# A change to a kernel

A Trainium2 kernel in Tile. Each change is traced through the code before it is run; then its result is given, and at the end why.

## The inputs

From the reference program:

~~~python
D_MODEL = 1024
BATCH = 1
SEQ = 128
DEPTH = 2
DEC_BATCH = 1
DEC_SEQ = 1024
PAST_LEN = 128
GRID_W = 64
D_MIX = 2 * D_MODEL
N_MIXERS = 4
D_BRANCH = D_MIX // N_MIXERS
HEAD_DIM = 64
N_HEADS = D_BRANCH // HEAD_DIM
N_DIR = 2
CHUNK = 64
CONV_W = 4
CONV_PAD = ((CONV_W - 1) // 2, CONV_W // 2)
LRU_C = 8.0
LORA_W = 64
LORA_A = 64
ROPE_BASE = 100.0
EPS = 1e-6
P_MLSTM = 5 * D_BRANCH + 4 * N_HEADS
P_LRU = 2 * D_BRANCH
P_RET = 4 * D_BRANCH
RWKV_SHIFT = 3 * D_BRANCH + LORA_W + LORA_A
P_RWKV = RWKV_SHIFT + D_BRANCH
P_IN = P_MLSTM + P_LRU + P_RET + P_RWKV
SPLITS = [P_MLSTM, P_MLSTM + P_LRU, P_MLSTM + P_LRU + P_RET]
kernel_name = 'hybrid_parallel_heads_diffusion_step'
~~~

The reference program's inputs, by name, type and shape:

~~~text
x_prompt: float32 [1, 128, 1024]
x_sample: float32 [1, 1024, 1024]
c: float32 [1, 1024]
state_mlstm_c: float32 [1, 2, 2, 8, 64, 64]
state_mlstm_n: float32 [1, 2, 2, 8, 64]
state_mlstm_m: float32 [1, 2, 2, 8]
state_lru_h: float32 [1, 2, 2, 512]
state_ret_r: float32 [1, 2, 2, 8, 64, 64]
state_rwkv_s: float32 [1, 2, 2, 8, 64, 64]
c_ctx: float32 [1024]
norm_g: float32 [2, 1024]
w_mod: float32 [2, 1024, 3072]
b_mod: float32 [2, 3072]
w_in: float32 [2, 1024, 7840]
w_out: float32 [2, 2048, 1024]
mlstm_gate_b: float32 [2, 32]
lru_conv_w: float32 [2, 4, 512]
lru_conv_b: float32 [2, 512]
lru_gate_w: float32 [2, 2, 2, 8, 64, 64]
lru_gate_b: float32 [2, 2, 2, 512]
lru_lambda: float32 [2, 2, 512]
ret_theta: float32 [2, 2, 8]
rwkv_mu: float32 [2, 1664]
rwkv_w0: float32 [2, 2, 512]
rwkv_w2: float32 [2, 2, 64, 512]
rwkv_a0: float32 [2, 2, 512]
rwkv_a2: float32 [2, 2, 64, 512]
rwkv_kk: float32 [2, 512]
rwkv_ka: float32 [2, 512]
rwkv_rk: float32 [2, 512]
final_g: float32 [1024]
~~~

## The kernel

This version passes the check below. Parts that the changes do not touch are left out, as marked.

~~~python
import numpy as np
from contextlib import ExitStack
import concourse.bass as bass
import concourse.bacc as _bacc
import concourse.tile as _tile
from concourse import mybir
from concourse.bass_utils import run_bass_kernel_spmd
F32 = mybir.dt.float32
F32R = mybir.dt.float32r
ACT = mybir.ActivationFunctionType
ALU = mybir.AluOpType
AXX = mybir.AxisListType.X
PSUM = bass.MemoryType.PSUM
DRAM = bass.MemoryType.DRAM
MUL, ADD, SUB, MAX, MIN = ALU.mult, ALU.add, ALU.subtract, ALU.max, ALU.min
D = 1024
KT = 8
NPT = 128
NST = 1024
T = NPT + NST
CH3 = 384
# ... lines 22 to 25 left out
class B:
# ... lines 27 to 29 left out
        self.st = ExitStack()
        self.anchors = None
    def pool(self, name, bufs=1, space=None, **kw):
        if space is not None:
            kw["space"] = space
        return self.st.enter_context(self.tc.tile_pool(name=name, bufs=bufs, **kw))
    def tt(self, e, out, a, b, op):
        return e.tensor_tensor(out=out, in0=a, in1=b, op=op)
    def stt(self, e, out, a, sc, b, op0, op1):
        assert e is self.v
        return e.scalar_tensor_tensor(out=out, in0=a, scalar=sc, in1=b, op0=op0, op1=op1)
    def ts(self, e, out, a, s1, op0, s2=None, op1=None):
        if s2 is None:
            return e.tensor_scalar(out=out, in0=a, scalar1=s1, scalar2=None, op0=op0)
        return e.tensor_scalar(out=out, in0=a, scalar1=s1, scalar2=s2, op0=op0, op1=op1)
    def act(self, out, a, f, scale=1.0, bias=0.0):
        return self.a.activation(out=out, in_=a, func=f, scale=scale, bias=bias)
    def mm(self, out, l, r, start=True, stop=True):
        i = self.t.matmul(out, l, r, start=start, stop=stop)
        if self.anchors is not None:
            self.anchors.append(i)
        return i
    def dma(self, out, in_):
        return self.s.dma_start(out=out, in_=in_)
# ... lines 54 to 74 left out
    def rw_shift(self, q, u, s, grid):
        mu, omu = self.rc["mu"][:, q:q + 1], self.rdc["omu"][:, q:q + 1]
        self.act(s, u, ACT.Identity, scale=omu)
        if not grid:
            for pp, k in self.parts(q, 832):
                so, ui = (s[pp, 1:], u[pp, :-1]) if k == 0 else (s[pp, :-1], u[pp, 1:])
                self.stt(self.v, so, ui, mu[pp], so, MUL, ADD)
            return
        for pp, k in self.parts(q, 416):
            if k < 2:
                sv, uv = (x[pp].rearrange("p (r w) -> p r w", w=64) for x in (s, u))
                so, ui = (sv[:, :, 1:64], uv[:, :, 0:63]) if k == 0 else (sv[:, :, 0:63], uv[:, :, 1:64])
            else:
                so, ui = (s[pp, 64:], u[pp, :-64]) if k == 2 else (s[pp, :-64], u[pp, 64:])
            self.stt(self.v, so, ui, mu[pp], so, MUL, ADD)
    def pst(self, tag="a"):
        return self.rps.tile([128, 512], F32, tag=tag, name=tag, bufs=2 if tag == "a" else 1)
    def rw_layer(self, l, col):
        self.rc = col
        rl = self.rl
        d = self.rdc = {}
        def newc(n, w):
            d[n] = rl.tile([128, w], F32, name="rwc_" + n)
            return d[n]
        self.ts(self.v, newc("omu", 13), col["mu"], -1.0, MUL, 1.0, ADD)
        self.ts(self.v, newc("w0h", 8), col["w0"], 0.5, MUL)
        self.ts(self.v, newc("a0h", 8), col["a0"], 0.5, MUL)
        self.ts(self.v, newc("ka2", 4), col["ka"], 0.5, MUL)
        self.ts(self.v, newc("ka1", 4), col["ka"], -0.5, MUL, 1.0, ADD)
        self.lw = rl.tile([128, 2, 512], F32, name="lora_w")
        self.dma(self.lw, self.i["rwkv_lora"][l])
        self.lx = rl.tile([128, T], F32, name="lora_x")
        for grid, s in ((False, slice(0, NPT)), (True, slice(NPT, T))):
            u = self.rt.tile([128, NST], F32, tag="ld", name="lu")[:, :s.stop - s.start]
            self.dma(u, self.uc("lwla", 0)[:, s])
            self.rw_shift(12, u, self.lx[:, s], grid)
        self.act(self.lx[0:64], self.lx[0:64], ACT.Tanh)
    def headsum(self, out_fn, src, n):
        for o in range(0, n, 512):
            ps = self.pst()
            self.mm(ps, self.c["bones"], src[:, o:o + 512])
            out_fn(ps, slice(o, o + 512))
    def rw_all(self, l):
        units = [(0, 0), (0, 1), (None, 0)] + [(p, su) for p in (1, 2, 3) for su in range(2)]
        for p in range(4):
            self.yc(3, p)
        P, S = {}, {}
        self.anchors = []
        def prepare(n):
            p, su = units[n]
            S[n] = {"f": self.rw_prep(P[p], "f", 8 * su), "b": self.rw_prep(P[p], "b", 0 if p is None else 8 - 8 * su)}
            for dn in "fb":
                self.rw_scores(dn, S[n][dn])
            with self.tc.high_priority(offset=HP2):
                self.rw_solve(S[n])
            for dn in "fb":
                self.rw_tokens(P[p], dn, S[n][dn])
            if n + 1 < len(units) and units[n + 1][0] != p:
                P[units[n + 1][0]] = self.rw_block(l, units[n + 1][0])
        P[0] = self.rw_block(l, 0)
        prepare(0)
        prepare(1)
# ... lines 137 to 142 stand in the diff
                prepare(n + 2)
            if n + 1 < len(units):
                with self.tc.high_priority(offset=HP2):
                    self.rw_mid(S[n + 1])
            if su or p is None:
                self.rw_final(l, P.pop(p))
    def rw_block(self, l, p):
        c, col = self.c, self.rc
        rp, rt = self.rp, self.rt
        grid = p is not None
        W = NST if grid else 4 * NPT
        segs = [(p, slice(0, NST))] if grid else [(q, slice(NPT * q, NPT * q + NPT)) for q in range(4)]
        src = slice(NPT, T) if grid else slice(0, NPT)
        X = dict(p=p, W=W, segs=segs, src=src)
        ld = lambda tag, name: rt.tile([128, NST], F32, tag=tag, name=name)[:, :W]
        for j, n in enumerate("rkv"):
            u = ld("ld", "u_" + n)
            X[n] = rp.tile([128, NST], F32, tag="s_" + n, name="s_" + n)[:, :W]
            for q, s in segs:
                self.dma(u[:, s], self.uc("rw_" + n, q)[:, src])
                self.rw_shift(4 * j + q, u[:, s], X[n][:, s], grid)
        r, k, v = X["r"], X["k"], X["v"]
        kk = X["kk"] = rp.tile([128, NST], F32, tag="kk", name="kk")[:, :W]
        for q, s in segs:
            self.ts(self.v, kk[:, s], k[:, s], col["kk"][:, q:q + 1], MUL)
        sq = ld("ld", "sq")
        self.act(sq, kk, ACT.Square)
        rn = ld("ld2", "rn")
        self.headsum(lambda ps, s: self.ts(self.v, rn[:, s], ps, 1e-24, MAX), sq, W)
        self.act(rn, rn, ACT.Ln)
        self.act(rn, rn, ACT.Exp, scale=-0.5)
        self.tt(self.g, kk, kk, rn, MUL)
        X["bo"] = self.dr.tile([128, NST], F32, tag="bo", name="bo")[:, :W]
        rk = ld("ld", "rk")
        for q, s in segs:
            self.stt(self.v, rk[:, s], r[:, s], col["rk"][:, q:q + 1], k[:, s], MUL, MUL)
        bs = ld("ld2", "bs")
        self.headsum(lambda ps, s: self.tt(self.v, bs[:, s], ps, v[:, s], MUL), rk, W)
# ... lines 181 to 208 stand in the diff
        di = "fb".index(dn)
        ch = lambda x: x.rearrange("p (c t) -> p c t", t=64)
        rt, rd = self.rt, self.rd
        tl = lambda tag: rt.tile([128, 512], F32, tag=tag, name=tag, bufs=TB)
        if X["p"] is None:
            segs = [(q, s, slice(0, NPT)) for q, s in X["segs"]]
        else:
            segs = [(X["p"], slice(0, 512), slice(NPT + 64 * c0, NPT + 64 * c0 + 512))]
        r, k, kk = (X[n][:, tk] for n in ("r", "k", "kk"))
        tw, ta, bb = tl("tw"), tl("ta"), tl("bb")
        for h, dst, b0 in ((0, tw, d["w0h"]), (1, ta, d["a0h"])):
            ps = self.pst()
            for q, s, x in segs:
                self.mm(ps[:, s], self.lw[HV[h], di, 128 * q:128 * q + 128], self.lx[HV[h], x])
                self.act(dst[:, s], ps[:, s], ACT.Tanh, scale=0.5, bias=b0[:, 4 * di + q:4 * di + q + 1])
        self.ts(self.v, tw, tw, 1.0, ADD)
        if dn == "f":
            self.v.tensor_tensor_scan(out=bb, data0=c["scan64"][:, 0:512], data1=tw, initial=0.0, op0=MUL, op1=ADD)
        else:
            self.v.tensor_tensor_scan(out=bb[:, ::-1], data0=c["scan64"][:, 1:513][:, ::-1], data1=tw[:, ::-1],
                                      initial=0.0, op0=MUL, op1=ADD)
        P = tw
        self.act(P, bb, ACT.Exp, scale=-CE)
        self.act(bb, bb, ACT.Exp, scale=CE)
# ... lines 233 to 237 left out
        AR = rd.tile([128, 8, 2, 64], F32, tag="AR" + dn, name="AR")
# ... lines 239 to 249 left out
        for q, s, _ in segs:
# ... lines 251 to 253 left out
        return dict(c0=c0, PL=PL, AR=AR, BK=BK, t12=t12)
    def rw_scores(self, dn, s):
        SC = s["SC"] = self.rd.tile([128, 8, 2, 128], F32, tag="SC" + dn, name="SC")
# ... lines 257 to 265 left out
    def rw_tokens(self, X, dn, s):
        rd, c0, AR, SC = self.rd, s["c0"], s["AR"], s["SC"]
# ... lines 268 to 276 left out
        ps = self.pst().rearrange("p (g x) -> p g x", x=128)
# ... lines 278 to 281 left out
        ps = self.pst().rearrange("p (g h x) -> p g h x", h=2, x=64)
# ... lines 283 to 296 left out
    def rw_solve(self, S):
        rt, dr, v = self.rt, self.dr, self.v
# ... lines 299 to 325 left out
    def rw_mid(self, S):
        rt = self.rt
        rows = lambda e, q: slice(64 * q + 32 * e, 64 * q + 32 * e + 32)
        cols = lambda e: slice(32 - 32 * e, 64 - 32 * e)
        D = [(e, S[dn], q) for e, dn in enumerate("fb") for q in range(2)]
# ... lines 331 to 334 left out
        ps = bps()
# ... lines 336 to 340 left out
        ps = bps()
# ... lines 342 to 345 left out
        ps = bps()
# ... lines 347 to 352 left out
        for dn in "fb":
            AR, SC, UV = (S[dn][n] for n in ("AR", "SC", "UV"))
# ... lines 355 to 361 left out
        for dn in "fb":
            SC, UV = S[dn]["SC"], S[dn]["UV"]
# ... lines 364 to 372 left out
        p, rd = X["p"], self.rd
        D, pu = {}, {}
# ... lines 375 to 426 left out
        self.act(e, ax, ACT.Exp, scale=-1.0)
# ... lines 428 to 437 left out
    def chain(self, prev, ins):
        if prev is not None:
            self.tc.add_manual_dep(ins.ins, prev.ins.name,
                                   mybir.DependencyInfo(mybir.DependencyClass.NoSync, mybir.DependencyReason.DATA),
                                   reason="bank")
        return ins
    def tok_norm_gate(self, pool, ps, y, p, m, gname, k2, tags, pt_tag):
        c = self.c
        sq = pool.tile([128, 18, 64], F32, tag=tags[0], name="nsq")
        yv = y.rearrange("p i (h d) -> p (i h) d", d=64)
        self.act(sq, yv, ACT.Square)
        ss = pool.tile([128, 18], F32, tag="nss", name="nss")
        self.v.tensor_reduce(out=ss, in_=sq, op=ADD, axis=AXX)
        self.act(ss, ss, ACT.Ln, scale=1.0 / (64 * k2 * k2), bias=c["eps"])
        self.act(ss, ss, ACT.Exp, scale=-0.5)
        self.tt(self.g, yv, yv, ss[:, :, None].broadcast_to([128, 18, 64]), MUL)
        g = pool.tile([128, T], F32, tag=tags[1], name="ng")
        self.dma(g, self.uc(gname, p))
        sg = sq.rearrange("p a d -> p (a d)")
# ... lines 457 to 469 left out
    def ml_layer(self, l):
        c = self.c
        self.load_consts(self.mp, ("mlm_f", "mlm_b"))
        tp = self.mp
# ... lines 474 to 476 left out
        ps = self.xps
        with self.tc.tile_pool(name="ml_gate", bufs=1, side=RIGHT) as gp:
# ... lines 479 to 553 left out
    def ml_pair(self, l, p):
        c = self.c
        H = (slice(0, 64), slice(64, 128))
        mp, ps = self.mq, self.xps
        uq = self.uc("ml_q", p)
        Q = []
# ... lines 560 to 577 left out
        for g in range(0, 9, 3):
            G = slice(g, g + 3)
# ... lines 580 to 582 left out
            kw = mp.tile([128, 3, 2, 2, 64], F32, tag="kw", name="mkw")
# ... lines 584 to 606 left out
            W = mp.tile([128, 2, 3, 128], F32, tag="W", name="mW", bufs=MLB)
# ... lines 608 to 624 left out
            hd = mp.tile([128, 2, 3, 2, 64], F32, tag="kw", name="mhd")
# ... lines 626 to 641 left out
        self.act(o, o, ACT.Tanh, scale=0.5)
# ... lines 643 to 646 left out
        rp = self.tp
# ... lines 648 to 666 left out
    def rt_pair(self, l, p):
        c, dd = self.c, self.rtd
        H = (slice(0, 64), slice(64, 128))
        rp, ps = self.tq, self.xps
        X = {}
        rcos = rp.tile([128, 9, 2, 64], F32, tag="U", name="rcos").rearrange("p i h e -> p (i h e)")[:, :NST]
        rsin = rp.tile([128, 9, 2, 64], F32, tag="R", name="rsin").rearrange("p i h e -> p (i h e)")[:, :NST]
# ... lines 674 to 676 left out
            x = X[n] = rp.tile([128, T], F32, tag=n, name="rt" + n)
# ... lines 678 to 691 left out
        D = rp.tile([128, 2, 128], F32, tag="D", name="rtD")
        E = rp.tile([128, 3, 2, 2, 64], F32, tag="kw", name="rtE")[:, 0].rearrange("p h d e -> p h (d e)")
# ... lines 694 to 703 left out
        QX = []
# ... lines 705 to 711 left out
        R = rp.tile([128, 9, 2, 64], F32, tag="R", name="rtR")
# ... lines 713 to 716 left out
            kw = rp.tile([128, 3, 2, 2, 64], F32, tag="kw", name="rkw")
# ... lines 718 to 739 left out
            sd = rp.tile([128, 2, 3, 128], F32, tag="kw", name="rsd")
# ... lines 741 to 757 left out
    def lr_layer(self, l, col):
# ... lines 759 to 762 left out
        sp = d["sp"] = lp.tile([128, 8], F32, name="lr_sp")
# ... lines 764 to 768 left out
    def lr_pair(self, l, p):
        c, dd = self.c, self.lrd
        col = dd["col"]
        lp, ps = self.lq, self.xps
# ... lines 773 to 776 left out
        W = lambda j: cw[:, 4 * j + p:4 * j + p + 1]
        self.act(xc, xb, ACT.Identity, scale=W(1), bias=col["cb"][:, p:p + 1])
# ... lines 779 to 785 left out
        for d in range(2):
            tr, ti = tl("tr"), tl("ti")
            for gi, dst in ((0, tr), (1, ti)):
                for o in range(0, T, CH3):
                    pt = ps.tile([128, 512], F32, tag="x2", name="lrg")
# ... lines 791 to 815 left out
        sg = tl("tr")
# ... lines 817 to 819 left out
    def open_main(self):
        self.consts()
        self.modp = self.pool("mod")
        self.dr = self.pool("dr1", bufs=2, space=DRAM)
        self.dr0 = self.pool("dr0", space=DRAM)
        self.params()
    def pmain(self):
        return self.mainps.tile([128, 512], F32, tag="main", name="main")
    def params(self):
        p = self.modp
        self.par = {}
        for n in ("ng", "fg", "bmod"):
# ... lines 832 to 834 left out
            self.par[n] = t
        sc = p.tile([128, KT, 2], F32, name="silu_c")
        t = p.tile([128, KT, 2], F32, name="c_in")
        self.dma(t, self.i["cT"])
        self.act(sc, t, ACT.Tanh, scale=0.5)
        self.stt(self.v, sc, sc, 1.0, t, ADD, MUL)
        self.ts(self.v, sc, sc, 0.5, MUL)
        self.sc = sc
        self.mod = [p.tile([128, 24, 2], F32, name="mod%d" % l) for l in range(2)]
    def modulation(self, l, ms, pool, tag="raw", bufs=2):
        for m in ms:
            w = pool.tile([128, KT, 128], F32, tag=tag, name="wmod", bufs=bufs)
            self.dma(w, self.i["w_mod"][l, m])
            ps = self.pmain()
# ... lines 849 to 880 stand in the diff
                if m % 2:
                    self.stt(self.v, hl[:, m, s], xs[:, m, s], sh, hh[:, m, s].bitcast(F32), ADD, SUB)
# ... lines 883 to 888 stand in the diff
    def in_proj(self, l, wp, sp, hh, hl, mods):
        n = 0
        mods = list(mods)
        rh = wp.tile([128, 3, KT, 128], F32R, name="wring_h")
        rl = wp.tile([128, 3, KT, 128], F32R, name="wring_l")
        pos = 0
        for t_, (kind, name, p, tiles) in enumerate(JOBS):
            nt = len(tiles)
            if pos + nt > 3:
                pos = 0
            with self.tc.high_priority(offset=HP2):
                for z, t in enumerate(tiles):
                    raw = wp.tile([128, KT, 128], F32, tag="raw", name="raw", bufs=2)
                    self.dma(raw, self.i["w_in"][l, t])
                    self.split_w(raw, rh[:, pos + z], rl[:, pos + z])
            hi, lo = rh[:, pos:pos + nt], rl[:, pos:pos + nt]
            pos += nt
            if kind == "C":
                dst = self.U[l, name, p] = self.dr0.tile([128, T], F32, name="u_%s_%d_%d" % (name, p, l))
                units = [(dst[:, o:o + CH3], slice(o, o + CH3), CH3) for o in range(0, T, CH3)]
            else:
                dst = self.U[l, name, p] = self.dr0.tile([9, 128, 256], F32, name="ut_%s_%d_%d" % (name, p, l))
                units = [(dst[i], slice(128 * i, 128 * i + 128), 256) for i in range(9)]
            for d, s, w in units:
                ps = self.pmain()
                j = 0
                for k in range(KT):
                    for a, b in ((hi, hh), (hi, hl), (lo, hh)):
                        if kind == "C":
                            x, y = a[:, 0, k], b[:, k, s]
                        else:
                            x, y = b[:, k, s], a[:, :, k]
                        self.mm(ps[:, :w], x, y, start=(j == 0), stop=(j == 3 * KT - 1))
                        j += 1
                with self.tc.high_priority(offset=HP2):
                    q = sp.tile([128, CH3], F32, tag="st", name="st", bufs=3)
                    if n % 2:
                        self.a.copy(q[:, :w], ps[:, :w])
                    else:
                        self.v.tensor_copy(q[:, :w], ps[:, :w])
                    n += 1
                    self.dma(d, q[:, :w])
            if mods and t_ > 8:
# ... lines 932 to 938 stand in the diff
            c = slice(o, o + CH3)
            yh = yp.tile([128, 4, CH3], F32R, tag="yh", name="yh")
            yl = yp.tile([128, 4, CH3], F32R, tag="yl", name="yl")
            for j, k in enumerate(ks):
                raw = yp.tile([128, CH3], F32, tag="yr", name="yr", bufs=1)
                self.dma(raw, self.Y[l, g, k][:, c])
                self.split_w(raw, yh[:, j], yl[:, j])
            for m in range(8):
                raw = wp.tile([128, 4, 128], F32, tag="oraw", name="oraw")
                hi = wp.tile([128, 4, 128], F32R, tag="owh", name="owh")
                lo = wp.tile([128, 4, 128], F32R, tag="owl", name="owl")
                self.dma(raw[:, :nk], self.i["w_out"][l, g, m][:, ks[0]:ks[0] + nk])
                self.split_w(raw[:, :nk], hi[:, :nk], lo[:, :nk])
                if o == 0:
                    X[m] = self.dr0.tile([128, T], F32, name="x_%d_%d_%d_%d" % (l, g, ks[0], m))
                xi = sp.tile([128, CH3], F32, tag="x", name="xi")
                self.dma(xi, self.X[m][:, c])
                ps = self.pmain()
                j = 0
# ... lines 958 to 979 stand in the diff
        self.ones = self.modp.tile([128, 128], F32, name="ones")
        self.v.memset(self.ones, 1.0)
# ... lines 982 to 996 stand in the diff
            def yc(m, p):
# ... lines 998 to 1016 stand in the diff
                    self.mp = Q("mp", **R)
                    self.ml_layer(l)
                    self.mq = Q("mq", **R)
                    for p in range(4):
                        self.ml_pair(l, p)
                    with ExitStack() as st2:
                        Q = lambda n, b=1, **kw: st2.enter_context(tc.tile_pool(name=n + "_%d" % l, bufs=b, **kw))
                        self.lp = Q("lp", **R)
                        self.lr_layer(l, self.load_cols(self.lp, l, ("cw", "cb", "lam", "gb", "h0"), "lr_"))
                        self.lq = Q("lq", **R)
                        for p in range(4):
                            self.lr_pair(l, p)
                    with ExitStack() as st2:
                        Q = lambda n, b=1, **kw: st2.enter_context(tc.tile_pool(name=n + "_%d" % l, bufs=b, **kw))
                        self.tp = Q("tp", **R)
                        self.rt_layer(l)
                        self.tq = Q("tq", **R)
# ... lines 1034 to 1067 stand in the diff
        for n in names:
            a = self.i["p_" + pre + n]
            col[n] = pool.tile([128, a.shape[2]], F32, name="c_" + pre + n)
            self.dma(col[n], a[l])
        return col
HP1 = 1000000
HP2 = 2000000
RIGHT = "right"
RDB = 2
SPREAD = 0.9
MB = 1
MLB = 1
YOB = 1
TB = 1
HV = (slice(0, 64), slice(64, 128))
def jobs():
    r, order = [], []
    t = 0
    def add(kind, name, p, n=1):
        nonlocal t
        r.append((kind, name, p, list(range(t, t + n))))
        t += n
    def ml(p):
# ... lines 1091 to 1097 left out
    def rt(p):
# ... lines 1099 to 1111 left out
def host_consts():
# ... lines 1113 to 1116 left out
    r["c_bones"] = np.kron(np.eye(2), np.ones((64, 64))).astype(np.float32)
# ... lines 1118 to 1128 left out
    r["c_rt_pos"] = np.stack([127 - np.arange(128), np.arange(128)], 1).astype(np.float32)
    tok = np.arange(NST)
    fr = np.float32(100.0) ** (-np.arange(16, dtype=np.float32) / np.float32(16))
    ang = np.concatenate([(tok // 64).astype(np.float32)[:, None] * fr, (tok % 64).astype(np.float32)[:, None] * fr], 1)
    cos, sin = np.cos(ang).T, np.sin(ang).T
    r["c_rcos"] = np.ascontiguousarray(np.tile(cos, (4, 1)))
    r["c_rsin"] = np.ascontiguousarray(np.tile(np.concatenate([-sin, sin], 0), (2, 1)))
    return r
def host(I):
    L = 2
    A = {k: np.asarray(v) for k, v in I.items()}
    r = host_consts()
    cont = np.ascontiguousarray
    x = np.concatenate([A["x_prompt"][0], A["x_sample"][0]], 0)
# ... lines 1143 to 1148 stand in the diff
    r["ng"] = flat(A["norm_g"])
    r["fg"] = flat(A["final_g"][None])
    w = A["w_in"]
    o_lr, o_rt, o_rw = 2592, 2592 + 1024, 2592 + 1024 + 2048
    gt = np.zeros((L, D, 128), np.float32)
    for d, s_ in ((0, 0), (64, 8), (32, 16), (96, 24)):
        gt[:, :, d:d + 8] = w[:, :, 2560 + s_:2560 + s_ + 8]
    src = {"ml_q": 0, "ml_k": 512, "ml_v": 1024, "ml_o": 1536, "ml_g": 2048, "lr_x": o_lr, "lr_g": o_lr + 512,
           "rt_q": o_rt, "rt_k": o_rt + 512, "rt_v": o_rt + 1024, "rt_g": o_rt + 1536,
           "rw_r": o_rw, "rw_k": o_rw + 512, "rw_v": o_rw + 1024, "lwla": o_rw + 1536, "rw_g": o_rw + 1664}
    tiles = []
    for kind, name, p, ts in JOBS:
        if name == "ml_gate":
            tiles.append(gt)
        elif name == "ml_vo":
            for n in ("ml_v", "ml_o"):
                tiles.append(w[:, :, src[n] + 128 * p:src[n] + 128 * p + 128])
        else:
            for j in range(len(ts)):
                o = src[name] + 128 * (p * len(ts) + j)
                tiles.append(w[:, :, o:o + 128])
    wi = np.stack(tiles, 1)
    r["w_in"] = cont(wi.reshape(L, len(tiles), 8, 128, 128).transpose(0, 1, 3, 2, 4))
    r["w_out"] = cont(A["w_out"].reshape(L, 4, 4, 128, 8, 128).transpose(0, 1, 4, 3, 2, 5))
    gb = np.zeros((L, 128, 1), np.float32)
# ... lines 1174 to 1179 stand in the diff
    r["mlstm_cn0"] = pairs(cn)
    r["ret_r0"] = pairs(A["state_ret_r"][0])
    r["ret_theta"] = cont(A["ret_theta"].reshape(L, 1, 16))
    r["rwkv_s0"] = cont(A["state_rwkv_s"][0].reshape(L, 2, 4, 2, 64, 64).transpose(0, 1, 2, 3, 5, 4).reshape(L, 2, 4, 128, 64))
    r["rwkv_lora"] = cont(np.concatenate([A["rwkv_w2"], A["rwkv_a2"]], 2).transpose(0, 2, 1, 3))
    gw = np.zeros((L, 4, 128, 4, 128), np.float32)
    for h in range(8):
        s_ = slice(64 * (h % 2), 64 * (h % 2) + 64)
        gw[:, h // 2, s_, :, s_] = A["lru_gate_w"][:, :, :, h].reshape(L, 4, 64, 64).transpose(0, 2, 1, 3)
    r["lru_gw"] = gw
    for n, k in (("cw", "lru_conv_w"), ("cb", "lru_conv_b"), ("lam", "lru_lambda"), ("gb", "lru_gate_b")):
        r["p_lr_" + n] = cols(A[k].reshape(L, -1))
    r["p_lr_h0"] = cols(A["state_lru_h"][0].reshape(L, -1))
    for n, k in (("mu", "mu"), ("w0", "w0"), ("a0", "a0"), ("kk", "kk"), ("ka", "ka"), ("rk", "rk")):
        r["p_rw_" + n] = cols(A["rwkv_" + k].reshape(L, -1))
    return r
OUTS = {"yT": (8, 128, T), "mlstm_cn": (2, 4, 128, 2, 65), "mlstm_m": (2, 2, 8, 1), "lru_h": (2, 2, 4, 128, 1),
        "ret_r": (2, 4, 128, 2, 64), "rwkv_s": (2, 2, 4, 128, 64)}
def unpack(o):
    cont = np.ascontiguousarray
    y = o["yT"].reshape(D, T).T
    up = lambda a: cont(a.reshape(2, 4, 2, 64, 2, a.shape[-1]).transpose(0, 2, 1, 4, 3, 5).reshape(2, 2, 8, 64, -1))
    cn = up(o["mlstm_cn"])
    sw = o["rwkv_s"].reshape(2, 2, 8, 64, 64).transpose(0, 1, 2, 4, 3)
    return (cont(y[:NPT])[None], cont(y[NPT:])[None], cont(cn[..., :64])[None], cont(cn[..., 64])[None],
            cont(o["mlstm_m"][..., 0])[None], cont(o["lru_h"].reshape(2, 2, 512))[None], up(o["ret_r"])[None],
            cont(sw)[None])
def kernel(**inputs):
# ... lines 1208 to 1210 left out
    ins = {n: nc.dram_tensor("in_" + n, a.shape, dt(a), kind="ExternalInput").ap() for n, a in arrays.items()}
# ... lines 1212 to 1216 left out
~~~

## The check

Each version is built for the chip and then run in the instruction-level simulator with its race detector on. The run must end, and the outputs must be finite and agree with the reference within bounds. A version can fail by a data race, a semaphore race, a deadlock, NaN or inf, wrong values, a read of memory that it has not written, or a refusal by the build. The simulator fills memory that was never written with NaN and refuses most reads of bytes that still belong to an earlier tile. Tile gives a tile its slot at its first write; tiles of one tag take their slots in the order in which the code first writes them, while other ready work may be reordered; a deadlock over slots is found when the kernel is built. The race detector takes semaphore waits and drains, with what follows from them, as order. Queue order serves between TensorE's matmuls and transposes, except in the row-tile case below; on another engine it does not order a compute instruction's write after an earlier compute instruction's read, whatever the distance. It also counts as data races, when nothing orders them, two engines on one PSUM bank and 32-partition quadrant, reads included; two matmuls from different row tiles of one tiling mode into one bank and quadrant; and two Pool instructions in which different Q7 cores both read or both write the same 16 partitions, the cores being counted from each operand's start partition. A wait on an engine's compute instruction covers its earlier compute instructions. Most reads of SBUF or PSUM bytes last written under another tensor's name are refused, padding included.

## Change 1, to the kernel above

~~~diff
--- before.py
+++ after.py
@@ -137,6 +137,8 @@
         with self.tc.high_priority(offset=HP2):
             self.rw_mid(S[0])
         for n, (p, su) in enumerate(units):
+            if su or p is None:
+                self.rw_gate(P[p])
             with self.tc.high_priority(offset=HP2):
                 self.rw_chain(l, P[p], su, S[n], S[n - 1] if su else None)
             if n + 2 < len(units):
@@ -181,28 +183,41 @@
         self.dma(X["bo"], bs)
         X["y"] = rp.tile([128, NST], F32, tag="y", name="y", bufs=2)[:, :W]
         return X
+    def rw_gate(self, X):
+        W = X["W"]
+        ld = lambda tag, name: self.rt.tile([128, NST], F32, tag=tag, name=name)[:, :W]
+        g, t = ld("ld2", "g"), ld("ld", "tg")
+        for q, s in X["segs"]:
+            self.dma(g[:, s], self.uc("rw_g", q)[:, X["src"]])
+        self.silu2(t, g, g)
+        b = ld("ld", "bg")
+        self.dma(b, X["bo"])
+        self.stt(self.v, b, b, 0.5, g, MUL, MUL)
+        X["A"], X["B"] = g, b
     def rw_final(self, l, X):
         c, y, W = self.c, X["y"], X["W"]
-        ld = lambda tag, name: self.rt.tile([128, NST], F32, tag=tag, name=name)[:, :W]
-        sq = ld("ld", "ysq")
-        self.act(sq, y, ACT.Square)
-        rn = ld("ld2", "yrn")
-        self.headsum(lambda ps, s: self.act(rn[:, s], ps, ACT.Ln, scale=1.0 / 64, bias=c["eps"]), sq, W)
-        self.act(rn, rn, ACT.Exp, scale=-0.5)
-        self.tt(self.g, y, y, rn, MUL)
-        vb = ld("ld2", "vb")
-        self.dma(vb, X["bo"])
-        self.tt(self.g, y, y, vb, ADD)
-        g = ld("ld2", "g")
-        for q, s in X["segs"]:
-            self.dma(g[:, s], self.uc("rw_g", q)[:, X["src"]])
-        self.silu2(sq, g)
-        self.stt(self.v, y, y, 0.5, sq, MUL, MUL)
-        for q, s in X["segs"]:
-            self.dma(self.Y[l, 3, q][:, X["src"]], y[:, s])
-    def silu2(self, out, g):
-        self.act(out, g, ACT.Tanh, scale=0.5)
-        self.stt(self.v, out, out, 1.0, g, ADD, MUL)
+        H = [slice(o, o + 512) for o in range(0, W, 512)]
+        q = [self.rt.tile([128, 512], F32, tag="yq", name="yq", bufs=2) for h in H]
+        for z, h in zip(q, H):
+            self.act(z, y[:, h], ACT.Square)
+        for z in q:
+            ps = self.pst()
+            self.mm(ps, c["bones"], z)
+            self.act(z, ps, ACT.Ln, scale=1.0 / 64, bias=c["eps"])
+        for z in q:
+            self.act(z, z, ACT.Exp, scale=-0.5)
+        for z, h in zip(q, H):
+            self.tt(self.g, z, z, X["A"][:, h], MUL)
+            self.stt(self.v, z, z, 0.5, y[:, h], MUL, MUL)
+            self.tt(self.v, y[:, h], z, X["B"][:, h], ADD)
+            for p, s in X["segs"]:
+                a, b = max(s.start, h.start), min(s.stop, h.stop)
+                if a < b:
+                    o = X["src"].start - s.start
+                    self.dma(self.Y[l, 3, p][:, a + o:b + o], y[:, a:b])
+    def silu2(self, t, g, out=None):
+        self.act(t, g, ACT.Tanh, scale=0.5)
+        self.stt(self.v, t if out is None else out, t, 1.0, g, ADD, MUL)
     def rw_prep(self, X, dn, c0):
         c, d = self.c, self.rdc
         tk = slice(64 * c0, 64 * c0 + 512)
@@ -849,32 +864,34 @@
             for k in range(KT):
                 self.mm(ps[:, 0:2], w[:, k], self.sc[:, k], start=(k == 0), stop=(k == KT - 1))
             self.ts(self.v, self.mod[l][:, m], ps[:, 0:2], self.par["bmod"][:, 24 * l + m:24 * l + m + 1], ADD)
-    def sumsq(self, pool, m, x, o, w=CH3):
-        if m == 0:
-            if o == 0:
-                self.ss = pool.tile([128, T], F32, tag="ss", name="ss")
-            self.act(self.ss[:, o:o + w], x, ACT.Square)
-        else:
-            q = pool.tile([128, w], F32, tag="ssq", name="ssq", bufs=2)
-            self.act(q, x, ACT.Square)
-            self.tt(self.v, self.ss[:, o:o + w], self.ss[:, o:o + w], q, ADD)
-    def rstd(self, pool):
-        r = pool.tile([128, T], F32, tag="rstd", name="rstd")
-        for o in range(0, T, CH3):
-            ps = self.pmain()
-            self.mm(ps[:, :CH3], self.ones, self.ss[:, o:o + CH3])
-            self.act(r[:, o:o + CH3], ps[:, :CH3], ACT.Ln, scale=1.0 / D, bias=self.c["eps"])
-            self.act(r[:, o:o + CH3], r[:, o:o + CH3], ACT.Exp, scale=-0.5)
-        return r
-    def norm_h(self, l, pool, xs, hh, hl):
-        r = self.rstd(pool)
+    def modulation0(self, pool, ps, between):
+        n = 0
+        for g in range(4):
+            pr = ps.tile([128, 512], F32, tag="row", name="row")
+            for kk in range(4):
+                w = pool.tile([128, 2, 512], F32, tag="w0", name="w0", bufs=4)
+                self.dma(w, self.i["w_mod0"][g, kk])
+                if n % 2 == 0:
+                    between(n // 2)
+                n += 1
+                for j in range(2):
+                    self.mm(pr[0:2], self.sc[:, 2 * kk + j], w[:, j], start=(kk + j == 0), stop=(kk + j == 4))
+            row = pool.tile([2, 512], F32, tag="row", name="mrow", bufs=2)
+            self.a.copy(row, pr[0:2])
+            pc = ps.tile([128, 512], F32, tag="col", name="col")[:, 0:8].rearrange("p (i c) -> p i c", c=2)
+            for i in range(4):
+                self.mm(pc[:, i], row[:, 128 * i:128 * i + 128], self.c["ident"][0:2, 0:2])
+            self.tt(self.v, self.mod[0][:, 4 * g:4 * g + 4], pc,
+                    self.par["bmod"][:, 4 * g:4 * g + 4, None].broadcast_to([128, 4, 2]), ADD)
+    def scales(self, l, pool):
+        sg = pool.tile([128, KT, 2], F32, name="sg")
+        self.ts(self.v, sg, self.mod[l][:, 8:16], 1.0, ADD)
+        self.tt(self.v, sg, sg, self.par["ng"][:, 8 * l:8 * l + 8, None].broadcast_to([128, KT, 2]), MUL)
+        return sg
+    def norm_h(self, l, xs, sg, r, hh, hl, o):
         mod = self.mod[l]
-        sg = pool.tile([128, KT, 2], F32, tag="sg", name="sg")
-        for m in range(KT):
-            self.ts(self.v, sg[:, m], mod[:, 8 + m], 1.0, ADD, self.par["ng"][:, 8 * l + m:8 * l + m + 1], MUL)
-        for o, w, g in ((0, 128, 0), (128, 256, 1), (384, 384, 1), (768, 384, 1)):
+        for s, g in ((slice(0, 128), 0), (slice(128, 384), 1)) if o == 0 else ((slice(o, o + CH3), 1),):
             for m in range(KT):
-                s = slice(o, o + w)
                 sh = mod[:, m, g:g + 1]
                 self.stt(self.v, xs[:, m, s], xs[:, m, s], sg[:, m, g:g + 1], r[:, s], MUL, MUL)
                 self.act(hh[:, m, s], xs[:, m, s], ACT.Identity, bias=sh)
@@ -883,6 +900,91 @@
                 else:
                     self.ts(self.g, xs[:, m, s], xs[:, m, s], sh, ADD)
                     self.tt(self.g, hl[:, m, s], xs[:, m, s], hh[:, m, s].bitcast(F32), SUB)
+    def first_norm(self, hh, hl):
+        with ExitStack() as st:
+            xp = st.enter_context(self.tc.tile_pool(name="xs0", bufs=1, side=RIGHT))
+            ps = st.enter_context(self.tc.tile_pool(name="ps0", bufs=1, space=PSUM))
+            xs = xp.tile([128, KT, T], F32, name="xs")
+            ss = xp.tile([128, T], F32, name="ss")
+            r = xp.tile([128, T], F32, name="rstd")
+            def load(m):
+                self.dma(xs[:, m], self.X[m])
+                if m == 0:
+                    self.act(ss, xs[:, m], ACT.Square)
+                else:
+                    q = xp.tile([128, T], F32, tag="ssq", name="ssq", bufs=2)
+                    self.act(q, xs[:, m], ACT.Square)
+                    self.tt(self.v, ss, ss, q, ADD)
+                if m == 7:
+                    for j in range(3):
+                        p = ps.tile([128, 512], F32, tag="ss%d" % j, name="pss")[:, :CH3]
+                        c = slice(CH3 * j, CH3 * j + CH3)
+                        self.mm(p, self.ones, ss[:, c])
+                        self.act(r[:, c], p, ACT.Ln, scale=1.0 / D, bias=self.c["eps"])
+                    self.act(r, r, ACT.Exp, scale=-0.5)
+            self.modulation0(xp, ps, load)
+            sg = self.scales(0, xp)
+            for o in range(0, T, CH3):
+                self.norm_h(0, xs, sg, r, hh, hl, o)
+    def tail(self, l, ks, open_h):
+        tc, tw = self.tc, dict(reuse_waits="tile")
+        nk = len(ks)
+        with ExitStack() as st:
+            P = lambda n, b=1, **kw: st.enter_context(tc.tile_pool(name=n + "_t%d" % l, bufs=b, **kw, **tw))
+            tp, xp = P("tw", side=RIGHT), P("xs", side=RIGHT)
+            ps = P("pt", 4, space=PSUM)
+            hi = tp.tile([128, nk, D], F32R, name="t_hi")
+            lo = tp.tile([128, nk, D], F32R, name="t_lo")
+            for j, k in enumerate(ks):
+                raw = tp.tile([128, D], F32, tag="t_raw", name="t_raw")
+                self.dma(raw, self.i["w_out3"][l, k])
+                self.split_w(raw, hi[:, j], lo[:, j])
+            xs = xp.tile([128, KT, T], F32, name="xs")
+            r = xp.tile([128, T], F32, name="rstd")
+            if l == 0:
+                hh, hl = open_h()
+                sg = self.scales(1, xp)
+            for o in range(0, T, CH3):
+                c = slice(o, o + CH3)
+                yh = tp.tile([128, nk, CH3], F32R, tag="t_yh", name="t_yh", bufs=2)
+                yl = tp.tile([128, nk, CH3], F32R, tag="t_yl", name="t_yl", bufs=2)
+                for j, k in enumerate(ks):
+                    raw = tp.tile([128, CH3], F32, tag="t_yr", name="t_yr", bufs=3)
+                    self.dma(raw, self.Y[l, 3, k][:, c])
+                    self.a.copy(yh[:, j], raw)
+                    self.tt(self.v, yl[:, j], raw, yh[:, j].bitcast(F32), SUB)
+                pss = ps.tile([128, 512], F32, tag="ss", name="pss", bufs=2)[:, :CH3]
+                late = []
+                def sq(m):
+                    q = xp.tile([128, CH3], F32, tag="ssq", name="ssq", bufs=3)
+                    self.act(q, xs[:, m, c], ACT.Square)
+                    late.append(lambda: self.mm(pss, self.ones, q, start=(m == 0), stop=(m == 7)))
+                for m in range(8):
+                    self.dma(xs[:, m, c], self.X[m][:, c])
+                    p = ps.tile([128, 512], F32, tag="main", name="main")
+                    j = 0
+                    for k in range(nk):
+                        for a, b in ((hi, yh), (hi, yl), (lo, yh)):
+                            self.mm(p[:, :CH3], a[:, k, 128 * m:128 * m + 128], b[:, k], start=(j == 0), stop=(j == 3 * nk - 1))
+                            j += 1
+                    if len(late) > 1:
+                        late.pop(0)()
+                    for s0, s1, e in ((0, 128, 0), (128, 384, 1)) if o == 0 else ((0, 384, 1),):
+                        x = xs[:, m, o + s0:o + s1]
+                        self.stt(self.v, x, p[:, s0:s1], self.mod[l][:, 16 + m, e:e + 1], x, MUL, ADD)
+                    if l == 0:
+                        self.dma(self.X[m][:, c], xs[:, m, c])
+                    sq(m)
+                for f in late:
+                    f()
+                self.act(r[:, c], pss, ACT.Ln, scale=1.0 / D, bias=self.c["eps"])
+                self.act(r[:, c], r[:, c], ACT.Exp, scale=-0.5)
+                if l == 0:
+                    self.norm_h(1, xs, sg, r, hh, hl, o)
+                else:
+                    for m in range(8):
+                        self.stt(self.v, xs[:, m, c], xs[:, m, c], self.par["fg"][:, m:m + 1], r[:, c], MUL, MUL)
+                        self.dma(self.o["yT"][m][:, c], xs[:, m, c])
     def split_w(self, raw, hi, lo):
         self.a.copy(hi, raw)
         self.tt(self.g, lo, raw, hi.bitcast(F32), SUB)
@@ -932,7 +1034,7 @@
                 z, m = mods.pop(0)
                 with self.tc.high_priority(offset=HP2):
                     self.modulation(z, [m], wp, "wmod", MB)
-    def out_proj(self, l, g, ks, wp, yp, sp, xs=None, npool=None, at=None):
+    def out_proj(self, l, g, ks, wp, yp, sp, at):
         nk = len(ks)
         X = [None] * 8
         for o in range(0, T, CH3):
@@ -958,22 +1060,20 @@
                 for k in range(nk):
                     for a, b in ((hi, yh), (hi, yl), (lo, yh)):
                         i = self.mm(ps[:, :CH3], a[:, k], b[:, k], start=(j == 0), stop=(j == 3 * nk - 1))
-                        if at is not None:
-                            anchors, n = at
-                            self.chain(anchors[min(len(anchors) - 1, int(len(anchors) * n * SPREAD / 864))], i)
-                            at = (anchors, n + 1)
+                        anchors, n, all_ = at
+                        self.chain(anchors[min(len(anchors) - 1, int(len(anchors) * n * SPREAD / all_))], i)
+                        at = (anchors, n + 1, all_)
                         j += 1
                 for s0, s1, e in ((0, 128, 0), (128, 384, 1)) if o == 0 else ((0, 384, 1),):
-                    out = xi[:, s0:s1] if xs is None else xs[:, m, o + s0:o + s1]
-                    self.stt(self.v, out, ps[:, s0:s1], self.mod[l][:, 16 + m, e:e + 1], xi[:, s0:s1], MUL, ADD)
-                if xs is None:
-                    self.dma(X[m][:, c], xi)
-                else:
-                    if l == 0:
-                        self.dma(X[m][:, c], xs[:, m, c])
-                    self.sumsq(npool, m, xs[:, m, c], o)
+                    self.stt(self.v, xi[:, s0:s1], ps[:, s0:s1], self.mod[l][:, 16 + m, e:e + 1], xi[:, s0:s1], MUL, ADD)
+                self.dma(X[m][:, c], xi)
         self.X = X
-        return at and at[1]
+        return at
+    def open_h(self, l):
+        ph = self.ph = ExitStack()
+        hp = ph.enter_context(self.tc.tile_pool(name="h_%d" % l, bufs=1, reuse_waits="tile"))
+        self.h = hp.tile([128, KT, T], F32R, name="hh"), hp.tile([128, KT, T], F32R, name="hl")
+        return self.h
     def build(self):
         tc = self.tc
         self.open_main()
@@ -982,15 +1082,8 @@
         self.U, self.Y = {}, {}
         self.X = [self.i["xT"][m] for m in range(8)]
         self.st, top = ExitStack(), self.st
-        R = dict(side=RIGHT)
-        xst = ExitStack()
-        xp = xst.enter_context(tc.tile_pool(name="xs_0", bufs=1, **R))
-        xs = xp.tile([128, KT, T], F32, name="xs")
-        for m in range(8):
-            self.dma(xs[:, m], self.X[m])
-        for o in range(0, T, CH3):
-            for m in range(8):
-                self.sumsq(xp, m, xs[:, m, o:o + CH3], o)
+        R, tw = dict(side=RIGHT), dict(reuse_waits="tile")
+        self.first_norm(*self.open_h(0))
         for l in range(2):
             self.uc = lambda n, p: self.U[l, n, p]
             self.ut = self.uc
@@ -998,19 +1091,13 @@
                 self.Y[l, m, p] = self.dr0.tile([128, T], F32, name="y_%d_%d_%d" % (m, p, l))
                 return self.Y[l, m, p]
             self.yc = yc
-            with ExitStack() as ph:
-                P = lambda n, b=1, **kw: ph.enter_context(tc.tile_pool(name=n + "_%d" % l, bufs=b, **kw))
-                hp, wp, sp = P("h"), P("w"), P("st")
+            with self.ph as ph:
+                P = lambda n, b=1, **kw: ph.enter_context(tc.tile_pool(name=n + "_%d" % l, bufs=b, **kw, **tw))
+                wp, sp = P("w"), P("st")
                 self.mainps = P("main", 2, space=PSUM)
-                if l == 0:
-                    self.modulation(0, range(16), wp)
-                hh = hp.tile([128, KT, T], F32R, name="hh")
-                hl = hp.tile([128, KT, T], F32R, name="hl")
-                self.norm_h(l, xp, xs, hh, hl)
-                xst.close()
-                self.in_proj(l, wp, sp, hh, hl, [(0, m) for m in range(16, 24)] + [(1, m) for m in range(24)] if l == 0 else [])
+                self.in_proj(l, wp, sp, *self.h, [(0, m) for m in range(16, 24)] + [(1, m) for m in range(24)] if l == 0 else [])
                 with tc.high_priority(offset=HP1), ExitStack() as st:
-                    Q = lambda n, b=1, **kw: st.enter_context(tc.tile_pool(name=n + "_%d" % l, bufs=b, **kw))
+                    Q = lambda n, b=1, **kw: st.enter_context(tc.tile_pool(name=n + "_%d" % l, bufs=b, **kw, **tw))
                     self.mlrow = self.dr.tile([2, 40, T], F32, tag="mlrow", name="mlrow")
                     self.mldec = self.dr.tile([40, 9], F32, tag="mldec", name="mldec")
                     self.xps = Q("xps", 1, space=PSUM)
@@ -1034,34 +1121,19 @@
                         for p in range(4):
                             self.rt_pair(l, p)
             with ExitStack() as ph:
-                P = lambda n, b=1, **kw: ph.enter_context(tc.tile_pool(name=n + "_%d" % l, bufs=b, **kw))
-                tw = dict(reuse_waits="tile")
+                P = lambda n, b=1, **kw: ph.enter_context(tc.tile_pool(name=n + "_%d" % l, bufs=b, **kw, **tw))
                 self.mainps = P("mo", space=PSUM)
-                wp, yp, sp = P("wo", 2, **tw), P("yo", YOB, **tw), P("so", 3, **tw)
-                with ExitStack() as st:
-                    Q = lambda n, b=1, **kw: st.enter_context(tc.tile_pool(name=n + "_%d" % l, bufs=b, **kw))
-                    with tc.high_priority(offset=HP1):
-                        self.rl, self.rp, self.rt = Q("rw_lora", **R, **tw), Q("rw_pair", **R, **tw), Q("rw_tmp", **R, **tw)
-                        self.rd = Q("rw_dir", RDB, **R, **tw)
-                        self.rps = Q("rw_ps", space=PSUM)
-                        self.rw_layer(l, self.load_cols(self.rl, l, ("mu", "w0", "a0", "kk", "ka", "rk"), "rw_"))
-                        self.rw_all(l)
-                    at, self.anchors = self.anchors, None
-                    n = 0
-                    for g in (0, 1, 2):
-                        n = self.out_proj(l, g, range(4), wp, yp, sp, at=(at, n))
-                    self.out_proj(l, 3, range(3), wp, yp, sp)
-                xst = ExitStack()
-                xp = xst.enter_context(tc.tile_pool(name="xs_%d" % (l + 1), bufs=1, **R))
-                xs = xp.tile([128, KT, T], F32, name="xs")
-                self.mainps = P("ml", 3, space=PSUM)
-                self.out_proj(l, 3, range(3, 4), wp, yp, sp, xs, xp)
-        self.mainps = xst.enter_context(tc.tile_pool(name="mf", bufs=2, space=PSUM))
-        r = self.rstd(xp)
-        for m in range(8):
-            self.stt(self.v, xs[:, m], xs[:, m], self.par["fg"][:, m:m + 1], r, MUL, MUL)
-            self.dma(self.o["yT"][m], xs[:, m])
-        xst.close()
+                wp, yp, sp = P("wo", 2), P("yo", YOB), P("so", 3)
+                with tc.high_priority(offset=HP1):
+                    self.rl, self.rp, self.rt = P("rw_lora", **R), P("rw_pair", **R), P("rw_tmp", **R)
+                    self.rd = P("rw_dir", RDB, **R)
+                    self.rps = P("rw_ps", space=PSUM)
+                    self.rw_layer(l, self.load_cols(self.rl, l, ("mu", "w0", "a0", "kk", "ka", "rk"), "rw_"))
+                    self.rw_all(l)
+                at, self.anchors = (self.anchors, 0, 864 + 144), None
+                for g, ks in ((0, range(4)), (1, range(4)), (2, range(4)), (3, range(2))):
+                    at = self.out_proj(l, g, ks, wp, yp, sp, at)
+            self.tail(l, (2, 3), lambda: self.open_h(1))
         top.close()
     def load_cols(self, pool, l, names, pre):
         col = {}
@@ -1143,6 +1215,7 @@
     r["xT"] = cont(x.T).reshape(8, 128, T)
     r["cT"] = cont(np.stack([A["c_ctx"], A["c"][0]], 1).reshape(8, 128, 2).transpose(1, 0, 2))
     r["w_mod"] = cont(A["w_mod"].reshape(L, 8, 128, 24, 128).transpose(0, 3, 2, 1, 4))
+    r["w_mod0"] = cont(A["w_mod"][0, :, :2048].reshape(4, 2, 128, 4, 512).transpose(3, 0, 2, 1, 4))
     cols = lambda a: cont(a.reshape(a.shape[0], -1, 128).transpose(0, 2, 1))
     flat = lambda a: cont(cols(a).transpose(1, 0, 2).reshape(128, -1))
     r["bmod"] = flat(A["b_mod"])
@@ -1174,6 +1247,7 @@
     for d, s_ in ((0, 0), (64, 8), (32, 16), (96, 24)):
         gb[:, d:d + 8, 0] = A["mlstm_gate_b"][:, s_:s_ + 8]
     r["mlstm_gb"] = gb
+    r["w_out3"] = cont(A["w_out"][:, 1536:].reshape(L, 4, 128, D))
     r["mlstm_m0"] = cont(A["state_mlstm_m"][0][..., None])
     cn = np.concatenate([A["state_mlstm_c"][0], A["state_mlstm_n"][0][..., None]], -1)
     pairs = lambda a: cont(a.reshape(L, 2, 4, 2, 64, a.shape[-1]).transpose(0, 2, 1, 4, 3, 5))
~~~

### Trace

Step 1. The diff in order.
- rw_all: `self.rw_gate(P[p])` is called before rw_chain when `su or p is None`.
- rw_gate: new. It takes tags "ld2", "ld" and "ld" in self.rt and keeps g and b in X["A"], X["B"]. rw_final now uses tag "yq" (bufs=2), PSUM tag "a", A and B. silu2 gains `out`.
- sumsq, rstd and the old norm_h go. modulation0 (PSUM tags "row", "col"), scales and a per-chunk norm_h come.
- first_norm: pools xs0 and ps0. tail: pools tw, xs and pt, and it takes over rwkv pairs 2 and 3.
- out_proj: `at` becomes a triple; the xs path goes. open_h: pool h_l.
- build: pools reuse_waits="tile"; rwkv pools join the outer stack.
- host: w_mod0 and w_out3.

Step 2. rw_gate's arithmetic. Before: y·rn + vb, times 0.5·silu2. Now g holds (tanh(g/2)+1)·g, and b = bo·0.5·g. rw_final forms z = rn·A, then z·0.5·y, then adds B. That equals 0.5·A·(y·rn + bo). In `self.silu2(t, g, g)` the stt reads t and g and writes g elementwise over the same range, so the in-place form is sound. Values agree.

Step 3. Slots in rw_gate. self.rt is `P("rw_tmp", **R)`, so b=1, and `self.rt.tile([128, NST], F32, tag=tag, name=name)` gives no bufs. "ld" and "ld2" therefore have one slot each. g takes ld2; tg takes ld and ends after silu2; bg takes ld. Then g and bg stay live until rw_final's `self.tt(self.g, z, z, X["A"][:, h], MUL)` and `self.tt(self.v, y[:, h], z, X["B"][:, h], ADD)`. The question is who else writes "ld" or "ld2" between the gate and the final.

Step 4. The loop by hand. units: 0=(0,0), 1=(0,1), 2=(None,0), 3=(1,0), 4=(1,1), 5=(2,0), 6=(2,1), 7=(3,0), 8=(3,1). prepare(n) ends with `if n + 1 < len(units) and units[n + 1][0] != p:` and then rw_block. So prepare(1) makes block None, prepare(2) block 1, prepare(4) block 2 and prepare(6) block 3.
- n=0: no gate; chain; prepare(2) with rw_block(1); no final. "ld" is free again afterwards.
- rw_prep's printed tags in self.rt are tw, ta and bb, none of them ld. Nothing printed intervenes here.
- n=2: gate(None); chain; prepare(4), whose units[5][0]=2 differs from 1, so rw_block(2) runs; mid; final(None). The block lies between the gate and its final.
- n=4: gate(1); prepare(6) with rw_block(3); final(1). Same pattern.
- n=8: no prepare; final follows directly.

Step 5. Does n=2 merely delay, or does it close a cycle? The None tiles cover only W=512 columns, but the slot is whole. rw_block(2) starts with `u = ld("ld", "u_" + n)` and `self.dma(u[:, s], ...)`. That first write needs the slot of bg, so it waits for final(None)'s tt on X["B"]. The scheduler may move ready work of final(None) ahead, so the question is whether that work can become ready.

final(None): z is "yq", its own tag with two slots; W=512 gives one z. Square needs only y from the chain. Then `ps = self.pst()` is PSUM tag "a", and Ln, Exp, the A product and the B add all follow from it. rw_block(2) calls headsum twice, each with `ps = self.pst()`, the same tag "a", and does so earlier in the code. Tiles of one tag are first written in code order, so final's `self.mm(ps, c["bones"], z)` comes after the headsum matmul of block 2. That matmul reads sq, which sits in "ld" and comes after u_r, u_k and u_v in the same slot.

The chain closes: u_r of block 2 waits on bg's release; the release waits on final's B add; that waits on final's ps; that waits on headsum's ps in block 2; that waits on sq; sq waits on u_r. The two buffers of tag "a" do not open it, since the order of first writes is what binds. Priority does not open it either. "ld2" adds a second ring through rn and X["A"].

Step 6. Did the earlier version hold these slots? Its rw_final took ysq, yrn, vb and g after prepare in the code and finished with them there, so nothing was held across rw_block. The cycle is new.

Step 7. modulation0. w_mod0 is (g,kk,p,j,n) and sc uses 2·kk+j, which matches. start fires at kk=j=0; stop at kk+j==4 is met only by (3,1). between gets 0..7, and load(7) closes ss. The transposing matmul has K=2 with row[2,128], output [128,2]. Four start groups share one bank, but each is a single matmul on its own columns; clearing has_written bits leaves data, as the Trainium skill's PSUM page states. Five banks (row, col, ss0 to ss2) fit in eight. mod[0] columns 0..15 are written before scales reads 8:16.

Step 8. tail. w_out3 rows 1536+128k match group 3. nk=2, so 6 matmuls per m, with start at j=0 and stop at 5. `late` holds q and m per call of sq; the pss group runs m=0..7 in order and is emptied before Ln. pt has tag main with 4 banks and ss with 2, six in all. xs is loaded from X before the stt, and the store follows it. Per partition, h 72 KiB, xs 36, weights 16 and small tiles stay well below the limit.

Step 9. out_proj's count: 288 per full group, three make 864, and ks=range(2) gives 144; the total is 1008 and `at` stays a triple. `with self.ph as ph` re-enters the stack holding h_l, which closes at the end of the block.

Step 10. Weighing. Values and shapes in the new head and tail hold up. The slot ring at n=2 in layer 0 rests on printed lines and exists on every schedule. Since it is over slots, the build should find it before any simulation. A space refusal from the 4 KiB of "yq" cannot be formed from the printed lines and ranks below. The forecast is a deadlock between rw_block(2) and rw_final(None).

Verdict before the run: it deadlocks (chance of passing: 4 in 100).

### Result

The version deadlocked.

~~~text
DeadlockException: Deadlock detected!
Tile u_r_12609 (needed by I-12611, InstDMACopy from kernel.py::53) is waiting for a slot of tag 'ld' of pool 'rw_tmp_0' (bufs=1); all of that tag's slots are held by bg_12125.
Tile yq_14287 (needed by I-14289, InstActivation from kernel.py::46) is waiting for a slot of tag 'yq' (without tag= or offset=, a tile's tag is its name) of pool 'rw_tmp_0' (bufs=2); all of that tag's slots are held by yq_12834, yq_14286.
Tile yr_17313 (needed by I-17314, InstDMACopy from kernel.py::53) is waiting for a slot of tag 'yr' (without tag= or offset=, a tile's tag is its name) of pool 'yo_0' (bufs=1); all of that tag's slots are held by yr_17309.
Tile yh_17307 (needed by I-17311, InstTensorCopy from kernel.py::989) is waiting for a slot of tag 'yh' (without tag= or offset=, a tile's tag is its name) of pool 'yo_0' (bufs=1); all of that tag's slots are held by yh_17105.
Tile oraw_17325 (needed by I-17328, InstDMACopy from kernel.py::53) is waiting for a slot of tag 'oraw' (without tag= or offset=, a tile's tag is its name) of pool 'wo_0' (bufs=2); all of that tag's slots are held by oraw_17261, oraw_17284.
Tile main_17246 (needed by I-17247, InstMatmult from kernel.py::48) is waiting for a slot of tag 'main' (without tag= or offset=, a tile's tag is its name) of pool 'mo_0' (bufs=1); all of that tag's slots are held by main_17223.
Tile owl_17263 (needed by I-17266, InstTensorTensor from kernel.py::37) is waiting for a slot of tag 'owl' (without tag= or offset=, a tile's tag is its name) of pool 'wo_0' (bufs=2); all of that tag's slots are held by owl_17217, owl_17240.
Tile xi_17290 (needed by I-17291, InstDMACopy from kernel.py::53) is waiting for a slot of tag 'x' of pool 'so_0' (bufs=3); all of that tag's slots are held by xi_17221, xi_17244, xi_17267.
[cut]
~~~

## Trying a fix

Step 5 found this fault: u_r_12609 is block 2's load, and bg_12125 is the gate tile of block None that holds 'ld'. The other printed waits follow; the message is cut. Calling `rw_gate` after `prepare(n + 2)` cures n=4 too, with no extra SBUF.

~~~diff
--- before.py
+++ after.py
@@ -138,10 +138,10 @@
             self.rw_mid(S[0])
         for n, (p, su) in enumerate(units):
-            if su or p is None:
-                self.rw_gate(P[p])
             with self.tc.high_priority(offset=HP2):
                 self.rw_chain(l, P[p], su, S[n], S[n - 1] if su else None)
             if n + 2 < len(units):
                 prepare(n + 2)
+            if su or p is None:
+                self.rw_gate(P[p])
             if n + 1 < len(units):
                 with self.tc.high_priority(offset=HP2):
~~~

Every `rw_block` now finishes with 'ld' and 'ld2' in code order before the gate takes them, and only `rw_mid` stands before `rw_final` frees them. The bo tiles are again read after the next block, as in the passing kernel. No tile is added, so space is unchanged. The remaining risk is a left-out use of these tags in `rw_mid`, or a fault in the new head or tail that the deadlock hid. Chance of passing: 77 in 100.

The patched version passed the check.

The run confirms that the patched version builds and passes, though it was not run on a chip. It cures the slot cycle. It gives up writing the gate before `rw_chain`, also at n=1, 6 and 8, where no block intervened. "Every `rw_block` now finishes" before the gate is false: blocks 2 and 3 follow gate(0); none stands between a gate and its final. The forecast's doubt about `rw_mid` concerned left-out lines.

## Why change 1 failed

The rule that decides comes from the message and the stated slot rules: with `bufs=1` a tile keeps the slot of its tag until its last access, for bg a read, and the next tile of that tag, later in code order, cannot be written before. A ring forms when that last access itself needs something ordered after the next tile. Its edge through PSUM tag "a" stays likely, since the printed part of the message does not name it.

The earlier kernel was protected because its `rw_final` took "ld" and "ld2" only after `prepare`, with the block's uses already written.

On a chip. The build stops while the instructions are being ordered, so no program exists and nothing reaches a chip.

The trace in hindsight. Steps 4 and 5 decided it: the loop by hand, then the ring through "ld". Recounted: 288 matmuls per full group, 864 and 144, total 1008; 6 per m in `tail`; `stop` met only at (3,1); 72, 36 and 16 KiB; 4 KiB for "yq". Step 4 rested on printed tags only, since parts of `rw_prep` and of the chain are left out. The pass of the patched version settles the doubts on space, `modulation0` and `tail` for the check.

To carry over. When work is hoisted so that its tiles stay live across a call that used to precede them, list the tags whose buffers those tiles fill and that the call also takes, and run the loop by hand for every trip on which the call fires between first write and last read. Then test whether the last read needs anything ordered after the tile of the call that waits: a result of it or, as is likely here, a slot of another tag, a PSUM one, that the call takes first.
